# A change to a kernel

A Trainium2 kernel in raw Bass. Each change is traced through the code before it is run; then its result is given, and at the end why.

## The inputs

From the reference program:

~~~python
D_MODEL = 1024
BATCH = 1
SEQ = 256
DEPTH = 1
HEAD_DIM = 64
BLOCK_Q = 128
N_SB_HEADS = 4
DIL_PATTERNS = ((128, 1), (512, 4), (2048, 16))
N_DIL_GROUPS = len(DIL_PATTERNS)
N_DIL_HEADS = 4
N_FOX_HEADS = 4
N_DIFF_HEADS = 4
DIFF_QK_DIM = HEAD_DIM // 2
N_BRANCH = 4
BRANCH_WIDTH = 4 * HEAD_DIM
D_FF = 4 * D_MODEL
RMS_EPS = 1e-6
N_ALIBI = N_DIL_GROUPS * N_DIL_HEADS + N_DIFF_HEADS
SB_W = N_SB_HEADS * HEAD_DIM
DIL_W = N_DIL_GROUPS * N_DIL_HEADS * HEAD_DIM
FOX_W = N_FOX_HEADS * HEAD_DIM
DIFF_QK_W = N_DIFF_HEADS * 2 * DIFF_QK_DIM
DIFF_V_W = N_DIFF_HEADS * HEAD_DIM
GATE_W = N_BRANCH * D_MODEL
SPLIT_SIZES = (SB_W,) * 3 + (DIL_W,) * 3 + (FOX_W,) * 3 + (N_FOX_HEADS,) + (DIFF_QK_W, DIFF_QK_W, DIFF_V_W) + (GATE_W,)
D_IN = sum(SPLIT_SIZES)
SPLIT_OFFSETS = tuple(sum(SPLIT_SIZES[:i + 1]) for i in range(len(SPLIT_SIZES) - 1))
D_MIX = D_MODEL
ATTN_WIDTH = D_MIX // 2
CONV_WIDTH = D_MIX - ATTN_WIDTH
N_HEADS = 8
CONV_KERNEL = 31
MOBA_BLOCK = 256
def setup_inputs(seed=0):
    out = dict(first_inputs(seed))
    for name, value in second_inputs(seed + 1).items():
        if name != "x":
            out[name + "_2"] = value
    return out
def setup_inputs(seed=0):
    import zlib
    import numpy as np
    out = dict(_drawn_inputs(seed))
    spreads = {}
    factors = {'lambda_k1': 2.991,
     'lambda_q2': 5.798,
     'lambda_k2': 5.549,
     'norm1_g_2': 5.032,
     'glu_b_2': 5.659,
     'q_norm_g_2': 8.0,
     'k_norm_g_2': 8.0,
     'dw_b_2': 10.284,
     'conv_ln_g_2': 18.052,
     'conv_ln_b_2': 20.333,
     'norm2_g_2': 3.906}
    for name, (base, spread) in spreads.items():
        noise = np.random.default_rng([zlib.crc32(name.encode()), seed]).standard_normal(out[name].shape)
        drawn = base * np.exp(spread * noise) if base else spread * noise
        out[name] = __import__('jax').numpy.asarray(drawn.astype(out[name].dtype))
    for name, factor in factors.items():
        out[name] = (out[name] * factor).astype(out[name].dtype)
    return out
~~~

## The kernel

This version passes the check below. Parts that the changes do not touch are left out, as marked.

~~~python
import concourse.bass as bass
from concourse import mybir
from contextlib import ExitStack
F32 = mybir.dt.float32
F32R = mybir.dt.float32r
ALU = mybir.AluOpType
ACT = mybir.ActivationFunctionType
AX = mybir.AxisListType
D = 1024
S = 256
EPS = 1e-6
DFF1 = 4096
# ... lines 13 to 21 left out
CST = {}
def _layout():
# ... lines 24 to 30 stand in the diff
    n = 0
    for name, w in (("ident", 128), ("maskF", 256)):
# ... lines 33 to 43 left out
PAIRS = {0: [(0, "qk", 0, 0.125), (256, "qk", 2, 1.0)],
# ... lines 45 to 49 left out
         6: [(0, "qk", 16, 0.125), (256, "qk", 18, 1.0)],
         7: [(0, "v", 1024, None)],
# ... lines 52 to 58 stand in the diff
PLAIN = [(0, 0), (0, 1), (1, 0), (1, 1)]
def order1(c):
# ... lines 61 to 66 left out
def timetable1():
    bg = {s: [] for s in range(72)}
# ... lines 69 to 97 left out
    rank = {"wr": 0, "so": 0, "fq": 0, "nl": 0}
    for s in bg:
# ... lines 100 to 124 stand in the diff
        self.e = e
        self.had = {}
    def wait_ge(self, sem, v):
        if v > self.had.get(sem.num, 0):
            self.e.wait_ge(sem, v)
            self.had[sem.num] = v
# ... lines 131 to 137 stand in the diff
    N0, N1 = CST["_n0"], CST["_n1"]
    raw = sb("raw", [128, NRAW, 2048])
# ... lines 140 to 144 left out
    ys = sb("ys", [128, 2, D])
    par = sb("par", [128, NPAR])
    cst = sb("cst", [128, N0])
# ... lines 148 to 150 left out
    with ExitStack() as r2:
# ... lines 152 to 161 left out
        nlf = sb("nlf", [128, 2, 128], c=r1)
# ... lines 163 to 182 stand in the diff
        g2.close()
    b = [ctx.enter_context(nc.psum_tensor(f"b{i}", [128, 512], F32)) for i in range(3)]
# ... lines 185 to 187 left out
    bank = {0: b[0][:], 1: b[1][:], 2: b[2][:], 3: SS[:, 0:512], 4: SS[:, 512:1024],
            5: TT[:, 0:512], 6: TT[:, 512:1024], 7: OO[:]}
# ... lines 190 to 197 stand in the diff
    s_ut, s_rt, s_cp = sem("s_uturn"), sem("s_rturn"), sem("s_convpe")
    s_az, s_at, s_ap, s_l1, s_l2 = sem("s_a_scores"), sem("s_a_turn"), sem("s_a_pv"), sem("s_ln1"), sem("s_ln2")
    s_hi, s_xh, s_ev, s_sq = sem("s_whi"), sem("s_xhi"), sem("s_evac"), sem("s_squares")
# ... lines 201 to 220 stand in the diff
        return par[:, o + i:o + i + n]
    ident = cst[:, 0:128]
# ... lines 223 to 238 left out
    unit_of = {}
    def group(i, *tag):
        unit_of[tag] = i
# ... lines 242 to 299 left out
    def done(*tag):
        return groups[tag] + 1
# ... lines 302 to 310 left out
    RS = {key: i for i, key in enumerate(["r1", "d0", "d1", "r2", "r3", "r4", "q0", "q1", "q2", "q3", "l0", "l1", "r5"])}
# ... lines 312 to 322 left out
    stat_s = [stat(2) for _ in range(8)]
# ... lines 324 to 329 left out
    gg = stat(8)
# ... lines 331 to 340 stand in the diff
    def qk_tile(i):
# ... lines 342 to 344 left out
    def rope_buf(i):
        rt = (PT2, S2)[i % 2].rearrange("p a b -> p (a b)")
        return rt[:, 0:512], rt[:, 512:1024]
# ... lines 348 to 363 left out
    zbank, tbank, obank = {}, {}, {}
    block = ctx.enter_context(nc.Block())
    @block.sync
    def _(e):
# ... lines 368 to 381 left out
        e.dma_start(cst[:, 128:N0], cst_d[:, 128:N0]).then_inc(d_cs1, 16)
        e.dma_start(cs1[:], cst_d[:, N0:N0 + N1]).then_inc(d_cs1, 16)
        at = unit_of["up", 1, 0, 0]
        for i in range(NRAW, nu):
            if i == at:
                w.wait_ge(s_mix, 4)
# ... lines 388 to 393 stand in the diff
            w.wait_ge(s_res, 12 + k + 1)
            e.dma_start(o_v[:, t, 512 * n:512 * n + 512], xr[:, t, 512 * n:512 * n + 512]).then_inc(d_out, 16)
        w.wait_ge(d_out, 64)
    @block.tensor
    def _(e):
        w = Gate(e)
        gone = {}
        def clear(bk):
            if bk in gone:
                w.wait_ge(*gone[bk])
        def turn4(dst, src, n=4):
            for k in range(n):
                ins = e.transpose(dst[:, 128 * k:128 * k + 128], src[:, 128 * k:128 * k + 128], ident)
            return ins
        def turn_x(key, src, n=4):
# ... lines 409 to 616 left out
        gone[0], gone[1] = (s_ev, 35), (s_ev, 36)
# ... lines 618 to 653 left out
        def up(name, j, src, hi, lo, first, tail=None):
# ... lines 655 to 675 left out
        gone[1] = (s_gm, 14)
        gone[2] = (s_gm, 15)
        for j in range(8):
# ... lines 679 to 682 left out
            for t in range(2):
                w.wait_ge(s_up, 2 * j + t + 1)
                turn_x(("H", j, t), ust[:, j % 2, t, :])
# ... lines 686 to 692 stand in the diff
        def rturn(i):
            w.wait_ge(s_ra, i + 1)
            clear(5)
# ... lines 696 to 717 stand in the diff
            clear(bk)
            p = 64 * (h % 2)
            Z, q, k = bank[bk], qk2T[p:p + 64, h // 2, :], qk2T[p:p + 64, 4 + h // 2, :]
            e.matmul(Z[:, 0:128], q[:, 0:128], k[:, 0:128], start=True, stop=True)
            e.matmul(Z[:, 128:384], q[:, 128:256], k, start=True, stop=True).then_inc(s_az, 1)
            gone[bk] = (s_ae, h + 1)
        def at(h):
            bk = tbank["a", h] = next_t()
            w.wait_ge(s_ae, h + 1)
            clear(bk)
            turn4(bank[bk], S2[:, h % 3, :], 3).then_inc(s_at, 1)
            gone[bk] = (s_ac, h + 1)
        def ap(h):
            w.wait_ge(s_ev, 36 + 10)
            w.wait_ge(s_ac, h + 1)
            clear(2)
            P, v = PT2[:, h % 2, :], V2[:, :, 64 * h:64 * h + 64]
            e.matmul(bank[2][:, 0:64], P[:, 0:128], v[:, 0, :], start=True, stop=True)
            e.matmul(bank[2][:, 64:128], P[:, 128:256], v[:, 0, :], start=True, stop=False)
            e.matmul(bank[2][:, 64:128], P[:, 256:384], v[:, 1, :], start=False, stop=True).then_inc(s_ap, 1)
            gone[2] = (s_aw, h + 1)
        def stages2(s):
            for name, i in BG2[s]:
                if name == "gt":
                    ut(i, 1)
                elif name == "ut":
# ... lines 744 to 757 stand in the diff
                w.wait_ge(s_xl, X["N2", t, ui] + 1)
                if ui == 0 and i == 0:
                    clear(t)
                elif ui == 0:
                    w.wait_ge(s_ev, 36 + 2 * (i - 1) + t + 1)
                product(("p2", i, ui, t), Ahi, Alo, 4 * ui, t, lambda c0, t=t: bank[t], ui == 0, ui == 1)
                if i == 0 and q == 0:
# ... lines 765 to 794 stand in the diff
                w.wait_ge(s_xl, X["Y", t, 1] + 1)
                product(("wo2", 1, n, t), Bhi, Blo, 4, t, lambda c0, bk=bk: bank[bk], False, True)
# ... lines 797 to 814 left out
    def _(e):
        w = Gate(e)
        n_own = [0]
        def own(ins):
            ins.then_inc(s_act, 1)
            n_own[0] += 1
            return n_own[0]
# ... lines 822 to 836 left out
        def x_hi(key, src=None):
            hi, lo, kc0, t, nk = xplace(key)
            ph, _ = split_view(hi, lo, kc0, t, nk)
            if src is None:
                w.wait_ge(s_xt, XT[key] + 1)
                src = bank[xbank[key]][:, 0:128 * nk].rearrange("p (k q) -> p k q", k=nk)
            e.copy(ph, src).then_inc(s_xh, 1)
# ... lines 844 to 894 left out
        def x(n):
# ... lines 896 to 898 left out
            if kind == "diff":
                for c in range(2):
                    P = Sb[:, n % 2, m * c:m * c + m]
                    ins = e.activation(P, P, ACT.Exp, bias=stat_m[i][:, c:c + 1], accum_out=stat_s[i][:, c:c + 1])
            else:
                P = Sb[:, n % 2, 0:128 * blocks_of(n)]
# ... lines 905 to 977 left out
        def out_proj(name, norm, o):
            for n in range(2):
                for t in range(2):
                    after(name, 0, n, t)
# ... lines 982 to 987 stand in the diff
                    if (t, n) != (0, 0):
# ... lines 989 to 1025 left out
        def turn2(t, n):
            w.wait_ge(s_res, 4 + 2 * t + n + 1)
# ... lines 1028 to 1032 left out
                turn2(*PLAIN[k - 1])
        def evac2(i, t):
# ... lines 1035 to 1048 stand in the diff
            w.wait_ge(s_ut, t + 1)
            for k in range(4):
                ins = e.activation(ca[:, k, 128 * t:128 * t + 128], bank[tbank["u", 1, t]][:, 128 * k:128 * k + 128],
# ... lines 1052 to 1085 stand in the diff
            w.wait_ge(s_am, h + 1)
            w.wait_ge(s_at, h - 2)
            e.activation(P[:, 0:128], Z[:, 0:128], ACT.Exp, bias=nm[:, 0:1], accum_out=l[:, 0:1])
            e.activation(P[:, 128:384], Z[:, 128:384], ACT.Exp, bias=nm[:, 1:2], accum_out=l[:, 1:2]).then_inc(s_ae, 1)
        def ac(h):
# ... lines 1091 to 1110 stand in the diff
                if i == 0 and q == 0:
                    turn2(1, 1)
# ... lines 1113 to 1116 left out
                    evac2(i - 1, 1)
                if q == (2 if i == 0 else 3):
# ... lines 1119 to 1136 stand in the diff
            w.wait_ge(s_mm, done("g", j, 1, t))
            w.wait_ge(s_rs, RS["r5"] + 1)
            w.wait_ge(s_u2, 2 * (j - 1) + t + 1)
            e.activation(ys[:, t, 0:n], bank[1 + t][:, 0:n], ACT.Silu, scale=r5_[:, t:t + 1]).then_inc(s_sg, 1)
# ... lines 1141 to 1160 left out
    def _(e):
        w = Gate(e)
        n_own = [0]
        def own(ins):
            ins.then_inc(s_dve, 1)
            n_own[0] += 1
            return n_own[0]
# ... lines 1168 to 1182 left out
        def x_lo(key, src=None):
            hi, lo, kc0, t, nk = xplace(key)
            ph, pl = split_view(hi, lo, kc0, t, nk)
            if src is None:
                src = bank[xbank[key]][:, 0:128 * nk].rearrange("p (k q) -> p k q", k=nk)
            w.wait_ge(s_xh, X[key] + 1)
            e.tensor_tensor(pl, src, ph.bitcast(F32), ALU.subtract).then_inc(s_xl, 1)
# ... lines 1190 to 1194 left out
        def variance(key, v, src, count):
            e.tensor_scalar(v, src, 1.0 / count, EPS, ALU.mult, ALU.add).then_inc(s_var, 1)
# ... lines 1197 to 1232 left out
            e.tensor_tensor(Sb[:, h % 2, 0:384], bank[zbank["sb", h]][:, 0:384], c1("MB"), ALU.add).then_inc(s_sm, 1)
# ... lines 1234 to 1240 left out
            e.tensor_tensor(zm, zm, bank[tbank["sb", h]][:, 0:384], ALU.subtract).then_inc(s_su, 1)
# ... lines 1242 to 1244 left out
                ins = e.tensor_copy(ys[:, qb, 64 * h:64 * h + 64], bank[obank["sb", h]][:, 64 * qb:64 * qb + 64])
            ins.then_inc(s_so, 1)
        def z(n):
# ... lines 1248 to 1256 left out
            if kind == "dil":
                P = Sb[:, n % 2, 0:3 * m]
                for g in range(3):
                    ins = e.scalar_tensor_tensor(
                        out=P[:, m * g:m * g + m], in0=c1("DD", 384 * g + off, m), scalar=-SL_DIL[g][h],
                        in1=SS[:, m * g:m * g + m], op0=ALU.mult, op1=ALU.add)
            elif kind == "fox":
                w.wait_ge(s_fq, 1)
                P = Sb[:, n % 2, 0:m]
                ins = e.scalar_tensor_tensor(
# ... lines 1267 to 1407 left out
        def out_proj(name, norm, base, gain):
            for n in range(2):
                for t in range(2):
                    before(name, 0, n, t)
                    if name == "wo" and (n, t) == (0, 0):
                        gated(*last)
# ... lines 1414 to 1419 stand in the diff
                    w.wait_ge(s_mm, done(name, 1, n, t))
# ... lines 1421 to 1432 left out
        def tables():
            w.wait_ge(d_par2, 16)
            for qk in range(2):
                g = par2[:, 1024 + 64 * qk:1088 + 64 * qk]
                for t in range(2):
# ... lines 1438 to 1440 left out
                    ins = e.tensor_tensor(RT2[:, o + 32:o + 64], par2[:, 1312 + 64 * t:1344 + 64 * t], g[:, 0:32],
                                          ALU.mult)
            ins.then_inc(s_rr, 1)
        for j in range(8):
            for q, (ui, t) in enumerate(FIRST if j == 0 else PLAIN):
                before("up", j, ui, t)
                if j == 0 and q == 0:
                    gained(("N1", 1, 1), pcol("g_mlp", 4, 4))
# ... lines 1449 to 1457 stand in the diff
            for t in range(2):
                if j >= 2:
                    w.wait_ge(s_mm, done("dn", j - 2, 1, 1))
# ... lines 1461 to 1488 left out
        def r0(i):
            w1, w2 = rope_buf(i)
            w.wait_ge(s_rq, i + 1)
            k = own(e.tensor_reduce(rp8[i], w1.rearrange("p (h d) -> p h d", h=8), AX.X, ALU.add))
            w.wait_ge(s_dve, k)
            variance(f"q{i}", rpv[i], rp8[i], 64)
# ... lines 1495 to 1501 stand in the diff
            sA = RT2[:, of:of + 32].unsqueeze(1).broadcast_to([128, 8, 32])
            sB = RT2[:, of + 32:of + 64].unsqueeze(1).broadcast_to([128, 8, 32])
            w.wait_ge(s_rs, RS[f"q{i}"] + 1)
            k = own(e.tensor_tensor(o3_, o3_, rpr[i].unsqueeze(2).broadcast_to([128, 8, 64]), ALU.mult))
            w.wait_ge(s_dve, k)
# ... lines 1507 to 1553 stand in the diff
            nm = stat_m[h]
            w.wait_ge(s_az, h + 1)
            k = own(e.tensor_tensor(Zd, Zd, maskF[:, 128:256].unsqueeze(1).broadcast_to([128, 2, 128]), ALU.add))
# ... lines 1557 to 1573 stand in the diff
                    r0(i)
                elif name == "r1":
                    r1(i)
                elif name == "ug":
# ... lines 1578 to 1589 stand in the diff
                if i == 0 and q == 0:
                    turn2(1, 1)
# ... lines 1592 to 1615 stand in the diff
        def gate_up(j, t):
            n = 128 * HC2[j]
            w.wait_ge(s_mm, done("u", j, 1, t))
            w.wait_ge(s_sg, 2 * j + t + 1)
            w.wait_ge(s_rs, RS["r5"] + 1)
# ... lines 1621 to 1650 left out
    def _(e):
# ... lines 1652 to 1654 left out
        def root(key, r, v, n):
            w.wait_ge(s_var, RS[key] + 1)
            e.tensor_tensor(r, v, mhalf[:, 0:n], ALU.pow).then_inc(s_rs, 1)
# ... lines 1658 to 1660 left out
        for hf in range(2):
            for n in (1, 2):
                for t in range(2):
                    mx = ys[:, t, 512 * hf:512 * hf + 512]
                    sg = gates[:, t, 1024 * n + 512 * hf:1024 * n + 512 * hf + 512]
                    w.wait_ge(s_gm, 8 * hf + 2 * n + t + 1)
                    if n == 2:
                        w.wait_ge(s_pm, 4 * hf + t + 1)
# ... lines 1669 to 1675 stand in the diff
                xs = xr[:, t, 512 * n:512 * n + 512]
                w.wait_ge(s_sq, SQ["N2", t, n] + 1)
                w.wait_ge(s_xt, XT["N2", t, n] + 1)
# ... lines 1679 to 1697 stand in the diff
def _constants():
    import numpy as np
    q = np.arange(128)
    ident = np.eye(128, dtype=np.float32)
    tri = np.where(q[None, :] <= q[:, None], 0.0, NEG).astype(np.float32)
    maskF = np.concatenate([np.zeros((128, 128), np.float32), tri], axis=1)
    DDs = []
    for window, dil in ((128, 1), (512, 4), (2048, 16), (10 ** 9, 1)):
        blocks = []
        for qo, ko in ((0, 0), (128, 0), (128, 128)):
            dist = (q[:, None] + qo) - (q[None, :] + ko)
            ok = (dist >= 0) & (dist % dil == 0) & (dist <= window)
            blocks.append(np.where(ok, dist, 1e30).astype(np.float32))
        DDs.append(np.concatenate(blocks, axis=1))
    kk, qq = q[:, None], q[None, :]
    strict = np.where(kk < qq, 0.0, NEG).astype(np.float32)
    MB = np.concatenate([strict, np.zeros((128, 128), np.float32), strict], axis=1)
    UO = np.concatenate([(kk <= qq).astype(np.float32), np.ones((128, 128), np.float32)], axis=1)
    LG = (kk >= qq).astype(np.float32)
    return np.ascontiguousarray(np.concatenate([ident, maskF] + DDs + [MB, UO, LG], axis=1), dtype=np.float32)
def _rope():
# ... lines 1719 to 1722 left out
    cos, sin = np.cos(ang).astype(np.float32), np.sin(ang).astype(np.float32)
    c = np.concatenate([cos, cos], axis=1)
# ... lines 1725 to 1730 stand in the diff
    from concourse.bass_utils import run_bass_kernel_spmd
    a = {k: np.asarray(v) for k, v in inputs.items()}
    col = lambda v, n: v.reshape(n, 128).T
    row = lambda v: np.broadcast_to(v.reshape(1, -1), (128, v.size))
    dw = a["dw_w_2"][0].reshape(31, 4, 128).transpose(2, 1, 0).reshape(128, 124)
    par = np.concatenate([
# ... lines 1737 to 1750 stand in the diff
    for name, v in arrays.items():
        v = np.ascontiguousarray(v)
        ins["in_" + name] = v
        args.append(nc.dram_tensor("in_" + name, v.shape, mybir.dt.from_np(v.dtype), kind="ExternalInput").ap())
    args.append(nc.dram_tensor("out_0", (S, D), F32, kind="ExternalOutput").ap())
# ... lines 1756 to 1758 left out
~~~

## The check

Each version is built for the chip and then run in the instruction-level simulator with its race detector on. The run must end, and the outputs must be finite and agree with the reference within bounds. A version can fail by a data race, a semaphore race, a deadlock, NaN or inf, wrong values, a read of memory that it has not written, or a refusal by the build. The simulator fills memory that was never written with NaN and refuses most reads of bytes that still belong to an earlier tile. The race detector takes semaphore waits and drains, with what follows from them, as order. Queue order serves between TensorE's matmuls and transposes, except in the row-tile case below; on another engine it does not order a compute instruction's write after an earlier compute instruction's read, whatever the distance. It also counts as data races, when nothing orders them, two engines on one PSUM bank and 32-partition quadrant, reads included; two matmuls from different row tiles of one tiling mode into one bank and quadrant; and two Pool instructions in which different Q7 cores both read or both write the same 16 partitions, the cores being counted from each operand's start partition. A wait on an engine's compute instruction covers its earlier compute instructions. Most reads of SBUF or PSUM bytes last written under another tensor's name are refused, padding included.

## Change 1, to the kernel above

~~~diff
--- before.py
+++ after.py
@@ -24,7 +24,7 @@
     n = 0
     for name, w in (("g_mix", 8), ("g_mlp", 8), ("g_fin", 8), ("g_n1", 8), ("g_n2", 8), ("glu_b", 8),
                     ("dw_w", 124), ("dw_b", 4), ("ln_g", 4), ("ln_b", 4), ("b_f", 4), ("lam", 128),
-                    ("g_diff", 64)):
+                    ("g_diff", 64), ("dwb_ph", 4)):
         PAR[name] = (n, w)
         n += w
     PAR["_n"] = n
@@ -52,7 +52,7 @@
          8: [(0, "qk", 20, 32 ** -0.5), (256, "qk", 22, 1.0)],
          9: [(0, "v", 1280, None)]}
 QP = [(c, col, dst, sc) for c in range(10) for col, kind, dst, sc in PAIRS[c] if kind == "qk"]
-CH2 = [(2048, 512), (0, 512), (512, 512), (1536, 512), (1024, 512)]
+CH2 = [(2048, 512), (1536, 512), (0, 512), (512, 512), (1024, 512)]
 HC2 = [4, 4, 4, 4, 4, 2]
 W_ACC = {(0, 0): 3, (1, 0): 4, (0, 1): 7, (1, 1): 0}
 FIRST = [(0, 0), (1, 0), (0, 1), (1, 1)]
@@ -100,25 +100,20 @@
         bg[s].sort(key=lambda x: rank.get(x[0], 1))
     return bg
 def timetable2():
-    bg = {s: [] for s in range(40)}
+    bg = {s: [] for s in range(24)}
     bg[2] += [("gt", 0)]
     bg[3] += [("gs", 0)]
     bg[4] += [("gt", 1)]
     bg[5] += [("gs", 1)]
-    for i, a in enumerate((7, 8, 12, 13)):
+    bg[7] += [("ut", 0)]
+    bg[8] += [("ut", 1), ("ug", 0)]
+    bg[9] += [("ug", 1)]
+    for i, a in enumerate((11, 12, 15, 16)):
         bg[a].append(("r0", i))
         bg[a + 2].append(("r1", i))
-        bg[a + (4 if i < 3 else 5)].append(("r2", i))
-    bg[15].insert(0, ("ut", 0))
-    bg[16].insert(0, ("ut", 1))
-    bg[16].append(("ug", 0))
-    bg[17].insert(0, ("ug", 1))
-    for m in range(16):
-        bg[18 + m].append(("cv", m))
-    for h in range(8):
-        a = 18 + 2 * (h // 2)
-        for k, name in enumerate(("az", "am", "at", "ac", "ap", "aw")):
-            bg[a + k].append((name, h))
+        bg[a + 4].append(("r2", i))
+    for s in range(10, 21):
+        bg[s].append(("cv", 2))
     return bg
 class Gate:
     def __init__(self, e):
@@ -131,7 +126,7 @@
 def program(nc, *args):
     with ExitStack() as ctx:
         build(nc, ctx, *args)
-def build(nc, ctx, x_d, w_in, w_br, w_out, w_up, w_dn, w_in2, w_out2, w_g2, w_u2, w_d2, par_d, par2_d, cst_d, out_d):
+def build(nc, ctx, x_d, w_in, w_br, w_out, w_up, w_dn, w_in2, w_out2, w_g2, w_u2, w_d2, par_d, par2_d, cst_d, tw_d, out_d):
     def sb(name, shape, dt=F32, c=ctx):
         return c.enter_context(nc.sbuf_tensor(name, shape, dt))
     NPAR = PAR["_n"]
@@ -163,20 +158,23 @@
         nsq = sb("nsq", [128, 256], c=r1)
         r1.close()
         r3 = ExitStack()
-        hhi = sb("hhi", [128, 2, 4, S], F32R, c=r3)
-        hlo = sb("hlo", [128, 2, 4, S], F32R, c=r3)
+        r4 = ExitStack()
+        hhi = sb("hhi", [128, 2, 4, S], F32R, c=r4)
+        hlo = sb("hlo", [128, 2, 4, S], F32R, c=r4)
+        r4.close()
+        tw = sb("tw", [128, 3, 2048], c=r3)
+        odd = sb("odd", [128, 2, 144], c=r3)
         ust = sb("ust", [128, 2, 2, 512], c=r3)
         V2 = sb("V2", [128, 2, 512], c=r3)
         tg = sb("tg", [128, 2, 512], c=r3)
-        cv = sb("cv", [128, 6, S], c=r3)
-        dg = sb("dg", [128, 6, 128], c=r3)
         rope = sb("rope", [128, 2, 256], c=r3)
         r3.close()
         gap.close()
         g2 = ExitStack()
         qk2T = sb("qk2T", [128, 8, S], c=g2)
         par2 = sb("par2", [128, 1024 + 128 + 256], c=g2)
-        ch = sb("ch", [128, 4, 288], c=g2)
+        ch = sb("ch", [128, 2, 288], c=g2)
+        hp = sb("hp", [128, 4, 144], c=g2)
         ca = sb("ca", [128, 4, S], c=g2)
         PT2 = sb("PT2", [128, 2, 512], c=g2)
         S2 = sb("S2", [128, 3, 384], c=g2)
@@ -190,8 +188,8 @@
     def sem(name):
         return ctx.enter_context(nc.semaphore(name))
     d_raw = [sem(f"d_raw{i}") for i in range(NRAW)]
-    d_x0, d_x1, d_par, d_cst, d_cs1, d_par2, d_out = [
-        sem(n) for n in ("d_x0", "d_x1", "d_par", "d_cst", "d_cs1", "d_par2", "d_out")]
+    d_x0, d_x1, d_par, d_cst, d_cs1, d_par2, d_tw, d_tw3, d_hp, d_out = [
+        sem(n) for n in ("d_x0", "d_x1", "d_par", "d_cst", "d_cs1", "d_par2", "d_tw", "d_tw3", "d_hp", "d_out")]
     s_mm, s_xt, s_tp = sem("s_mm"), sem("s_xt"), sem("s_tp")
     s_sz, s_sc, s_spv = sem("s_sb_scores"), sem("s_sb_sums"), sem("s_sb_pv")
     s_z, s_zd, s_t, s_o, s_fc = sem("s_scores"), sem("s_scores_half"), sem("s_pturn"), sem("s_pv"), sem("s_fsum")
@@ -201,20 +199,19 @@
     s_lx, s_tpa, s_sl, s_sx = sem("s_lamexp"), sem("s_pair_act"), sem("s_sb_ln"), sem("s_sb_exp")
     s_e, s_pc, s_fl, s_sig, s_up = sem("s_exp"), sem("s_pcopy"), sem("s_fln"), sem("s_sigmoid"), sem("s_relu2")
     s_gs, s_rq, s_q2, s_ae, s_ac = sem("s_glusig"), sem("s_rsq"), sem("s_qk2"), sem("s_a_exp"), sem("s_a_copy")
-    s_cm, s_cf, s_ln, s_sg, s_u2 = sem("s_convmul"), sem("s_convfin"), sem("s_lnsilu"), sem("s_silu"), sem("s_gateup")
+    s_aw, s_ln, s_sg, s_u2 = sem("s_a_write"), sem("s_lnsilu"), sem("s_silu"), sem("s_gateup")
     s_act = sem("s_act_step")
     s_lo, s_xg, s_xl, s_var, s_lam = sem("s_wlo"), sem("s_xgain"), sem("s_xlo"), sem("s_var"), sem("s_lam")
     s_f, s_tpd, s_sm, s_ss, s_su, s_so = [
         sem(n) for n in ("s_flogit", "s_pair_dve", "s_sb_mask", "s_sb_soft", "s_sb_sub", "s_sb_out")]
     s_zf, s_m, s_cb, s_w, s_fm, s_fq, s_nl = [
         sem(n) for n in ("s_bias", "s_max", "s_combine", "s_write", "s_fmin", "s_fcum", "s_nlf")]
-    s_dn, s_gm, s_mix, s_res, s_dg, s_rr, s_r1 = [
-        sem(n) for n in ("s_diffnorm", "s_gated", "s_mixed", "s_resid", "s_diag", "s_ropetab", "s_roped")]
-    s_ug, s_rv, s_am, s_aw, s_ca, s_lv = [
-        sem(n) for n in ("s_glu", "s_r4", "s_a_max", "s_a_write", "s_convdve", "s_lnnorm")]
+    s_dn, s_gm, s_mix, s_res, s_rr, s_ra = [
+        sem(n) for n in ("s_diffnorm", "s_gated", "s_mixed", "s_resid", "s_ropetab", "s_roped")]
+    s_ug, s_rv, s_am, s_al, s_ca, s_cf, s_lv = [
+        sem(n) for n in ("s_glu", "s_r4", "s_a_max", "s_a_recip", "s_convdve", "s_convfin", "s_lnnorm")]
     s_dve = sem("s_dve_step")
-    s_rs, s_pm, s_pg, s_pad, s_ra, s_pa = [
-        sem(n) for n in ("s_rsqrt", "s_mixadd", "s_gfin", "s_pad", "s_ropeadd", "s_convadd")]
+    s_rs, s_pm, s_pg, s_pad = [sem(n) for n in ("s_rsqrt", "s_mixadd", "s_gfin", "s_pad")]
     s_pool = sem("s_pool_step")
     def pcol(name, i=0, n=1):
         o, w = PAR[name]
@@ -331,10 +328,11 @@
     rp8, rpv, rpr = [stat(8) for _ in range(4)], [stat(8) for _ in range(4)], [stat(8) for _ in range(4)]
     bs, mv, lnv, lnr = [[stat(n) for _ in range(2)] for n in (6, 2, 1, 1)]
     RT, RT2 = rope[:, 0, :], rope[:, 1, :]
-    diag = [V2[:, i // 4, 128 * (i % 4):128 * (i % 4) + 128] for i in range(8)] + [dg[:, i, :] for i in range(6)]
-    apart = [j for j in range(31) if j % 3 == 2 or j >= 27]
-    on_pe = [(3, j) for j in range(31)] + [(2, j) for j in apart]
-    muls = [(j, k) for j in range(31) for k in (1, 2) if j and j not in apart]
+    NT, NSH = 4, 16
+    cph = ca[:, 2:4, :].rearrange("p k t -> p (k t)").rearrange("p (i u) -> p i u", i=NT)
+    cdv = ust[:, 1, 0, :].rearrange("p (k t) -> p k t", k=2)
+    co = ust[:, 0, :, :].rearrange("p a b -> p (a b)").rearrange("p (k t) -> p k t", k=4)
+    NBK = {0: 1, 1: 2}
     BG1, BG2 = timetable1(), timetable2()
     x_v = x_d.rearrange("(t p) d -> p t d", p=128)
     o_v = out_d.rearrange("(t p) d -> p t d", p=128)
@@ -388,6 +386,10 @@
                 w.wait_ge(s_pm, 8)
                 w.wait_ge(s_xl, X["M", 1, 1] + 1)
                 e.dma_start(par2[:], par2_d).then_inc(d_par2, 16)
+            if i == unit_of["p2", 3, 0, 0]:
+                w.wait_ge(s_mm, done("dn", 7, 1, 1))
+                for q in range(3):
+                    e.dma_start(tw[:, q, :], tw_d[:, 2048 * q:2048 * q + 2048]).then_inc(d_tw, 16)
             load(i)
         for k in range(4):
             t, n = k // 2, k % 2
@@ -686,7 +688,7 @@
         down("dn", 7, "H", True, lambda k: k and turn_res("N2", *((0, 0), (0, 1), (1, 0))[k - 1]))
         def ut(i, c):
             bk = tbank["u", c, i] = next_t()
-            w.wait_ge(s_ev, 36 + (6 if c == 0 else 0) + i + 1)
+            w.wait_ge(s_ev, 36 + (2 if c == 0 else 0) + i + 1)
             clear(bk)
             turn4(bank[bk], ys[:, i, 512 * c:512 * c + 512]).then_inc(s_ut, 1)
             gone[bk] = (s_gs, i + 1) if c else (s_ug, i + 1)
@@ -696,22 +698,21 @@
             turn4(bank[5], rope_buf(i)[0]).then_inc(s_rt, 1)
             gone[5] = (s_q2, i + 1)
         def conv(m):
+            i = m // 4
             if m == 0:
+                w.wait_ge(s_pad, 1)
                 w.wait_ge(s_ug, 2)
-                w.wait_ge(s_pad, 1)
-                w.wait_ge(s_dg, 14)
+                w.wait_ge(d_hp, 64)
+                w.wait_ge(d_tw, 48)
                 clear(7)
-            for jt in range(4 * m, min(4 * m + 4, len(on_pe))):
-                k, jj = on_pe[jt]
-                if jt < len(diag):
-                    tap = diag[jt]
-                else:
-                    tap = dg[:, (jt - len(diag)) % 6, :]
-                    w.wait_ge(s_dg, jt + 1)
-                o = bank[7][:, 0:256] if k == 3 else bank[7][:, 256:512]
-                e.matmul(o, tap, ch[:, k, jj:jj + 256], start=(k, jj) in ((3, 0), (2, 2)),
-                         stop=jj == 30).then_inc(s_cp, 1)
-            gone[7] = (s_cf, 2)
+            if m == 12:
+                w.wait_ge(d_tw3, 16)
+            for j in range(4 * (m % 4), 4 * (m % 4) + 4):
+                ins = e.matmul(bank[7][:, 128 * i:128 * i + 128], tw[:, i % 3, 128 * j:128 * j + 128],
+                               hp[:, i, j:j + 128], start=j == 0, stop=j == NSH - 1)
+            if m % 4 == 3:
+                ins.then_inc(s_cp, 1)
+                gone[7] = (s_cf, 1)
         def az(h):
             bk = zbank["a", h] = 3 + h % 2
             w.wait_ge(s_q2, 4)
@@ -744,14 +745,6 @@
                     ut(i, 0)
                 elif name == "r2":
                     rturn(i)
-                elif name == "cv":
-                    conv(i)
-                elif name == "az":
-                    az(i)
-                elif name == "at":
-                    at(i)
-                elif name == "ap":
-                    ap(i)
         gone[0], gone[1] = gone[W_ACC[1, 1]], (s_up, 15)
         for i in range(5):
             for q, (ui, t) in enumerate(FIRST if i == 0 else PLAIN):
@@ -765,30 +758,50 @@
                     turn_res("N2", 1, 1)
                 stages2(4 * i + q)
         gone[0], gone[1] = (s_ev, 45), (s_ev, 46)
-        for s in range(20, 34):
-            stages2(s)
+        stages2(20)
+        for k in range(9):
+            if k < 8:
+                az(k)
+            if k < 6:
+                conv(2 * k)
+            if k:
+                at(k - 1)
+            if k < 6:
+                conv(2 * k + 1)
+            if k:
+                ap(k - 1)
         for t in range(2):
             key = ("Y", t, 0)
             xbank[key] = next_t()
             w.wait_ge(s_aw, 8)
             turn_x(key, ys[:, t, 0:512])
-        for t in range(2):
+        for m in range(12, 16):
+            conv(m)
+        def ln_turn(p):
+            bk = NBK[p]
+            clear(bk)
             w.wait_ge(s_ca, 2)
-            w.wait_ge(s_cf, 2)
-            clear(t)
-            for k in range(4):
-                ins = e.transpose(bank[t][:, 128 * k:128 * k + 128], ca[:, k, 128 * t:128 * t + 128], ident)
+            for k in range(2):
+                e.transpose(bank[bk][:, 128 * k:128 * k + 128], cdv[:, k, 128 * p:128 * p + 128], ident)
+            w.wait_ge(s_cf, 1)
+            for i in range(NT):
+                q = 64 * (p ^ (i % 2))
+                ins = e.transpose(bank[bk][:, 256 + 64 * i:320 + 64 * i], cph[q:q + 64, i, :], ident[q:q + 64, q:q + 64])
             ins.then_inc(s_l1, 1)
-        for t in range(2):
-            w.wait_ge(s_lv, t + 1)
-            turn4(bank[t], ys[:, t, 512:1024]).then_inc(s_l2, 1)
-            gone[t] = (s_ln, t + 1)
+        def ln_back(p):
+            w.wait_ge(s_lv, p + 1)
+            turn4(bank[NBK[p]], ys[:, p, 512:1024]).then_inc(s_l2, 1)
+            gone[NBK[p]] = (s_ln, p + 1)
         for n in range(2):
             for t in range(2):
                 bk = W_ACC[t, n]
                 w.wait_ge(s_xl, X["Y", t, 0] + 1)
                 clear(bk)
                 product(("wo2", 0, n, t), Bhi, Blo, 0, t, lambda c0, bk=bk: bank[bk], True, False)
+                if n == 0:
+                    ln_turn(t)
+        for p in range(2):
+            ln_back(p)
         for t in range(2):
             for n in range(2):
                 bk = W_ACC[t, n]
@@ -982,6 +995,8 @@
                     if name == "wo" and (n, t) == (1, 0):
                         x_hi(("M", 0, 1))
                         x_hi(("M", 1, 1))
+            if name == "wo2":
+                ln_silu()
             for t in range(2):
                 for n in range(2):
                     after(name, 1, n, t)
@@ -1035,14 +1050,11 @@
             w.wait_ge(s_mm, done("p2", i, 1, t))
             w.wait_ge(s_rv, 1)
             r = r4_[:, t:t + 1]
-            if i in (0, 3):
+            if i in (0, 1):
                 o = ys[:, t, 512:1024] if i == 0 else ys[:, t, 0:512]
-            elif i in (1, 2):
-                o = ust[:, 0, t, :]
-                if i == 2:
-                    w.wait_ge(s_ra, t + 1)
+            elif i in (2, 3):
+                o = ust[:, i - 2, t, :]
             else:
-                w.wait_ge(s_cp, 8)
                 o = V2[:, t, :]
             e.mul(o, bank[t], r).then_inc(s_ev, 1)
         def gs(t):
@@ -1052,34 +1064,20 @@
                                    ACT.Sigmoid, bias=pcol("glu_b", 4 + k))
             ins.then_inc(s_gs, 1)
         def r0(i):
-            w.wait_ge(s_ev, 36 + 2 + i + 1)
+            w.wait_ge(s_ev, 36 + 4 + i + 1)
             w.wait_ge(s_rt, i - 1)
-            e.activation(rope_buf(i)[0], ust[:, 0, i % 2, :], ACT.Square).then_inc(s_rq, 1)
+            e.activation(rope_buf(i)[0], ust[:, i // 2, i % 2, :], ACT.Square).then_inc(s_rq, 1)
         def r2(i):
             qk, t = i // 2, i % 2
             w.wait_ge(s_rt, i + 1)
             e.mul(qk2T[:, 4 * qk:4 * qk + 4, 128 * t:128 * t + 128], bank[5].rearrange("p (k q) -> p k q", k=4),
                   0.125 if qk == 0 else 1.0).then_inc(s_q2, 1)
-        n_mul = [0]
-        def conv(m):
-            if m == 0:
-                w.wait_ge(s_ug, 2)
-                w.wait_ge(s_pad, 1)
-            for j in range(2 * m, min(2 * m + 2, 31)):
-                for k in (1, 2):
-                    src = ch[:, k, j:j + 256]
-                    wc = pcol("dw_w", 31 * k + j)
-                    if j == 0:
-                        e.activation(ca[:, k, :], src, ACT.Identity, bias=pcol("dw_b", k), scale=wc).then_inc(s_cm, 1)
-                    elif j not in apart:
-                        i = n_mul[0]
-                        w.wait_ge(s_pa, i - 4)
-                        e.mul(cv[:, i % 5, :], src, wc).then_inc(s_cm, 1)
-                        n_mul[0] += 1
-            if m == 11:
-                w.wait_ge(s_cp, len(on_pe))
-                e.activation(ca[:, 3, :], bank[7][:, 0:256], ACT.Identity, bias=pcol("dw_b", 3)).then_inc(s_cf, 1)
-                e.copy(ch[:, 3, 0:256], bank[7][:, 256:512]).then_inc(s_cf, 1)
+        def phases():
+            w.wait_ge(s_pad, 1)
+            w.wait_ge(s_ug, 2)
+            for k in range(2):
+                e.dma_start(hp[64:128, 2 * k, 0:143], odd[0:64, k, 0:143]).then_inc(d_hp, 16)
+                e.dma_start(hp[0:64, 2 * k + 1, 0:143], odd[64:128, k, 0:143]).then_inc(d_hp, 16)
         def am(h):
             Z, P = bank[zbank["a", h]], S2[:, h % 3, :]
             nm, l = stat_m[h], stat_s[h]
@@ -1091,20 +1089,22 @@
             w.wait_ge(s_at, h + 1)
             w.wait_ge(s_ap, h - 1)
             e.copy(PT2[:, h % 2, 0:384], bank[tbank["a", h]][:, 0:384]).then_inc(s_ac, 1)
+        def aw(h):
+            w.wait_ge(s_ap, h + 1)
+            w.wait_ge(s_al, h + 1)
+            w.wait_ge(s_ut, 4)
+            e.mul(ys[:, 0, 64 * h:64 * h + 64], bank[2][:, 0:64], stat_s[h][:, 0:1])
+            e.mul(ys[:, 1, 64 * h:64 * h + 64], bank[2][:, 64:128], stat_s[h][:, 1:2]).then_inc(s_aw, 1)
         def stages2(s):
             for name, i in BG2[s]:
                 if name == "gs":
                     gs(i)
+                elif name == "ug" and i == 1:
+                    phases()
                 elif name == "r0":
                     r0(i)
                 elif name == "r2":
                     r2(i)
-                elif name == "cv":
-                    conv(i)
-                elif name == "am":
-                    am(i)
-                elif name == "ac":
-                    ac(i)
         for i in range(5):
             for q, (ui, t) in enumerate(plain_order(i == 0)):
                 after("p2", i, ui, t)
@@ -1119,18 +1119,29 @@
                     evac2(i, 0)
                 stages2(4 * i + q)
         evac2(4, 1)
-        for s in range(20, 34):
-            stages2(s)
+        stages2(20)
+        for k in range(9):
+            if k < 8:
+                am(k)
+            if k == 5:
+                w.wait_ge(s_cp, 1)
+                e.dma_start(tw[:, 0, :], tw_d[:, 3 * 2048:4 * 2048]).then_inc(d_tw3, 16)
+            if k:
+                ac(k - 1)
+                aw(k - 1)
         x_hi(("Y", 0, 0))
         x_hi(("Y", 1, 0))
-        for t in range(2):
-            w.wait_ge(s_l2, t + 1)
-            for k in range(4):
-                ins = e.activation(ch[:, k, 128 * t:128 * t + 128], bank[t][:, 128 * k:128 * k + 128], ACT.Silu,
-                                   bias=pcol("ln_b", k), scale=pcol("ln_g", k))
-            ins.then_inc(s_ln, 1)
-            w.wait_ge(s_ln, t + 1)
-            x_hi(("Y", t, 1), ch[:, :, 128 * t:128 * t + 128])
+        def ln_silu():
+            for p in range(2):
+                w.wait_ge(s_l2, p + 1)
+                for k in range(4):
+                    ins = e.activation(co[:, k, :].rearrange("p (u r) -> p r u", r=2)[:, p, :],
+                                       bank[NBK[p]][:, 128 * k:128 * k + 128], ACT.Silu, bias=pcol("ln_b", k),
+                                       scale=pcol("ln_g", k))
+                ins.then_inc(s_ln, 1)
+            w.wait_ge(s_ln, 2)
+            for t in range(2):
+                x_hi(("Y", t, 1), co[:, :, 128 * t:128 * t + 128])
         out_proj("wo2", "N3", o5)
         def silu(j, t):
             n = 128 * HC2[j]
@@ -1414,6 +1425,11 @@
                     if name == "wo" and (n, t) == (1, 0):
                         x_lo(("M", 0, 1))
                         x_lo(("M", 1, 1))
+                    if name == "wo2" and (n, t) == (1, 0):
+                        ln()
+            if name == "wo2":
+                for t in range(2):
+                    x_lo(("Y", t, 1), co[:, :, 128 * t:128 * t + 128])
             for t in range(2):
                 for n in range(2):
                     before(name, 1, n, t)
@@ -1449,9 +1465,6 @@
                     stats("r2", o2, SQ["N1", 1, 1] + 1)
             if j == 2:
                 tables()
-            if 3 <= j < 7:
-                for i in range(8 * (j - 3), min(8 * (j - 3) + 8, len(diag))):
-                    e.tensor_scalar(diag[i], ident, pcol("dw_w", 93 + i), None, ALU.mult).then_inc(s_dg, 1)
             if j:
                 for n, t in PLAIN:
                     before("dn", j - 1, n, t)
@@ -1495,7 +1508,7 @@
         def r1(i):
             qk, t = i // 2, i % 2
             w1, w2 = rope_buf(i)
-            o3_ = ust[:, 0, t, :].rearrange("p (h d) -> p h d", h=8)
+            o3_ = ust[:, qk, t, :].rearrange("p (h d) -> p h d", h=8)
             w13, w23 = w1.rearrange("p (h d) -> p h d", h=8), w2.rearrange("p (h d) -> p h d", h=8)
             of = (qk * 2 + t) * 64
             cA = RT[:, of:of + 64].unsqueeze(1).broadcast_to([128, 8, 64])
@@ -1507,47 +1520,49 @@
             w.wait_ge(s_rr, 1)
             e.tensor_tensor(w13, o3_, cA, ALU.mult)
             e.tensor_tensor(w23[:, :, 0:32], o3_[:, :, 32:64], sA, ALU.mult)
-            e.tensor_tensor(w23[:, :, 32:64], o3_[:, :, 0:32], sB, ALU.mult).then_inc(s_r1, 1)
+            k = own(e.tensor_tensor(w23[:, :, 32:64], o3_[:, :, 0:32], sB, ALU.mult))
+            w.wait_ge(s_dve, k)
+            e.tensor_tensor(w1, w1, w2, ALU.add).then_inc(s_ra, 1)
         def ug(t):
             w.wait_ge(s_ut, 2 + t + 1)
             w.wait_ge(s_gs, t + 1)
             w.wait_ge(s_pad, 1)
-            for k in range(4):
-                ins = e.scalar_tensor_tensor(
-                    out=ch[:, k, 30 + 128 * t:158 + 128 * t], in0=bank[tbank["u", 0, t]][:, 128 * k:128 * k + 128],
+            src = bank[tbank["u", 0, t]]
+            for k in range(2):
+                e.scalar_tensor_tensor(
+                    out=ch[:, k, 30 + 128 * t:158 + 128 * t], in0=src[:, 128 * k:128 * k + 128],
                     scalar=pcol("glu_b", k), in1=ca[:, k, 128 * t:128 * t + 128], op0=ALU.add, op1=ALU.mult)
+            u0 = 15 + 64 * t
+            for k in range(2):
+                a = src[:, 256 + 128 * k:384 + 128 * k].rearrange("p (u r) -> p r u", r=2)
+                g = ca[:, 2 + k, 128 * t:128 * t + 128].rearrange("p (u r) -> p r u", r=2)
+                bias = pcol("glu_b", 2 + k)
+                for i, p in ((2 * k, 0), (2 * k + 1, 64)):
+                    e.scalar_tensor_tensor(
+                        out=hp[p:p + 64, i, u0:u0 + 64], in0=a[p:p + 64, 0, :], scalar=bias[p:p + 64, :],
+                        in1=g[p:p + 64, 0, :], op0=ALU.add, op1=ALU.mult)
+                ins = e.scalar_tensor_tensor(out=odd[:, k, u0:u0 + 64], in0=a[:, 1, :], scalar=bias, in1=g[:, 1, :],
+                                             op0=ALU.add, op1=ALU.mult)
             ins.then_inc(s_ug, 1)
-        part = cv[:, 5, :]
-        k_part = [0]
-        def conv(m):
-            for j in range(2 * m, min(2 * m + 2, 31)):
-                x0, x1_ = ch[:, 0, j:j + 256], ch[:, 1, j:j + 256]
+        n_tap = [0]
+        k_tap = [0, 0]
+        def conv(n):
+            for i in range(n_tap[0], min(n_tap[0] + n, 62)):
+                j, k = i // 2, i % 2
+                x = ch[:, k, j:j + 256]
+                tap = pcol("dw_w", 31 * k + j)
+                w.wait_ge(s_dve, k_tap[k])
                 if j == 0:
                     w.wait_ge(s_ug, 2)
-                    k = own(e.tensor_scalar(ca[:, 0, :], x0, pcol("dw_w", 0), pcol("dw_b", 0), ALU.mult, ALU.add))
+                    k_tap[k] = own(e.tensor_scalar(ca[:, k, :], x, tap, pcol("dw_b", k), ALU.mult, ALU.add))
+                elif j < 30:
+                    k_tap[k] = own(e.scalar_tensor_tensor(out=ca[:, k, :], in0=x, scalar=tap, in1=ca[:, k, :],
+                                                          op0=ALU.mult, op1=ALU.add))
                 else:
-                    w.wait_ge(s_dve, k_part[0])
-                    k = own(e.scalar_tensor_tensor(out=ca[:, 0, :], in0=x0, scalar=pcol("dw_w", j), in1=ca[:, 0, :],
-                                                   op0=ALU.mult, op1=ALU.add))
-                if j == 2:
-                    k = own(e.tensor_scalar(part, x1_, pcol("dw_w", 31 + j), None, ALU.mult))
-                elif j in apart:
-                    w.wait_ge(s_dve, k_part[0])
-                    k = own(e.scalar_tensor_tensor(out=part, in0=x1_, scalar=pcol("dw_w", 31 + j), in1=part,
-                                                   op0=ALU.mult, op1=ALU.add))
-                k_part[0] = k
-                for jt in range(2 * j, min(2 * j + 2, len(on_pe))):
-                    if jt >= len(diag):
-                        k_, jj = on_pe[jt]
-                        q = (jt - len(diag)) % 6
-                        w.wait_ge(s_cp, jt - 6 + 1)
-                        e.tensor_scalar(dg[:, q, :], ident, pcol("dw_w", 31 * k_ + jj), None, ALU.mult).then_inc(s_dg, 1)
-        def conv_end():
-            w.wait_ge(s_dve, k_part[0])
-            w.wait_ge(s_pa, len(muls))
-            e.tensor_tensor(ca[:, 1, :], ca[:, 1, :], part, ALU.add).then_inc(s_ca, 1)
-            w.wait_ge(s_cf, 2)
-            e.tensor_tensor(ca[:, 2, :], ca[:, 2, :], ch[:, 3, 0:256], ALU.add).then_inc(s_ca, 1)
+                    ev = lambda a: a.rearrange("p (u r) -> p r u", r=2)
+                    e.scalar_tensor_tensor(out=cdv[:, k, :].rearrange("p (r u) -> p r u", r=2), in0=ev(x), scalar=tap,
+                                           in1=ev(ca[:, k, :]), op0=ALU.mult, op1=ALU.add).then_inc(s_ca, 1)
+            n_tap[0] += n
         def am(h):
             Z = bank[zbank["a", h]]
             Zd = Z.rearrange("p (a b) -> p a b", a=2)[:, :, 0:128]
@@ -1557,17 +1572,9 @@
             w.wait_ge(s_dve, k)
             e.tensor_reduce(nm[:, 0:1], Z[:, 0:128], AX.X, ALU.max, negate=True)
             e.tensor_reduce(nm[:, 1:2], Z[:, 128:384], AX.X, ALU.max, negate=True).then_inc(s_am, 1)
-        k_al = {}
         def at(h):
             w.wait_ge(s_ae, h + 1)
-            k_al[h] = own(e.reciprocal(stat_s[h], stat_s[h]))
-        def aw(h):
-            o = bank[2][:, 0:128].rearrange("p (a d) -> p a d", a=2)
-            w.wait_ge(s_ap, h + 1)
-            w.wait_ge(s_dve, k_al[h])
-            w.wait_ge(s_ut, 4)
-            e.tensor_tensor(ys[:, :, 64 * h:64 * h + 64], o, stat_s[h].unsqueeze(2).broadcast_to([128, 2, 64]),
-                            ALU.mult).then_inc(s_aw, 1)
+            e.reciprocal(stat_s[h], stat_s[h]).then_inc(s_al, 1)
         def stages2(s):
             for name, i in BG2[s]:
                 if name == "r0":
@@ -1578,12 +1585,6 @@
                     ug(i)
                 elif name == "cv":
                     conv(i)
-                elif name == "am":
-                    am(i)
-                elif name == "at":
-                    at(i)
-                elif name == "aw":
-                    aw(i)
         for i in range(5):
             for q, (ui, t) in enumerate(FIRST if i == 0 else PLAIN):
                 before("p2", i, ui, t)
@@ -1592,24 +1593,30 @@
                     k_x = stats2()
                 stages2(4 * i + q)
         before("wo2", 0, 0, 0)
-        for s in range(20, 34):
-            stages2(s)
-        conv_end()
+        stages2(20)
+        for k in range(9):
+            if k < 8:
+                am(k)
+            conv(5)
+            if k:
+                at(k - 1)
         x_lo(("Y", 0, 0))
         x_lo(("Y", 1, 0))
-        k_mv = []
-        for t in range(2):
-            w.wait_ge(s_l1, t + 1)
-            k = own(e.bn_stats(bs[t], bank[t]))
-            w.wait_ge(s_dve, k)
-            k = own(e.bn_aggr(mv[t], bs[t]))
-            w.wait_ge(s_dve, k)
-            variance(f"l{t}", lnv[t], mv[t][:, 1:2], 1)
-        for t in range(2):
-            w.wait_ge(s_rs, RS[f"l{t}"] + 1)
-            e.tensor_scalar(ys[:, t, 512:1024], bank[t], mv[t][:, 0:1], lnr[t], ALU.subtract, ALU.mult).then_inc(s_lv, 1)
-        for t in range(2):
-            x_lo(("Y", t, 1), ch[:, :, 128 * t:128 * t + 128])
+        w.wait_ge(s_cp, NT)
+        e.tensor_tensor(cph, bank[7].rearrange("p (i u) -> p i u", i=NT),
+                        pcol("dwb_ph", 0, NT).unsqueeze(2).broadcast_to([128, NT, 128]), ALU.add).then_inc(s_cf, 1)
+        def ln():
+            for p in range(2):
+                w.wait_ge(s_l1, p + 1)
+                k = own(e.bn_stats(bs[p], bank[NBK[p]]))
+                w.wait_ge(s_dve, k)
+                k = own(e.bn_aggr(mv[p], bs[p]))
+                w.wait_ge(s_dve, k)
+                variance(f"l{p}", lnv[p], mv[p][:, 1:2], 1)
+            for p in range(2):
+                w.wait_ge(s_rs, RS[f"l{p}"] + 1)
+                e.tensor_scalar(ys[:, p, 512:1024], bank[NBK[p]], mv[p][:, 0:1], lnr[p], ALU.subtract,
+                                ALU.mult).then_inc(s_lv, 1)
         ends.pop(groups["wo2", 0, 0, 0] - 1, None)
         w.wait_ge(s_dve, k_x)
         out_proj("wo2", "N3", 8, "g_n2")
@@ -1669,7 +1676,9 @@
                     e.tensor_tensor(mx, mx, sg, ALU.add).then_inc(s_pm, 1)
         root("r2", r2_, smx["r2"][1], 2)
         w.wait_ge(s_mix, 4)
-        e.memset(ch[:, :, 0:30], 0.0).then_inc(s_pad, 1)
+        e.memset(ch[:, :, 0:30], 0.0)
+        e.memset(odd[:, :, 0:15], 0.0)
+        e.memset(hp[:, :, 0:15], 0.0).then_inc(s_pad, 1)
         w.wait_ge(d_par2, 16)
         for t in range(2):
             for n in range(2):
@@ -1679,19 +1688,8 @@
                 e.tensor_tensor(xs, xs, par2[:, 512 * n:512 * n + 512], ALU.mult).then_inc(s_pg, 1)
         root("r3", r3_, smx["r3"][1], 2)
         root("r4", smx["r4"][2], smx["r4"][1], 2)
-        def rope_add(i):
-            w1, w2 = rope_buf(i)
-            w.wait_ge(s_r1, i + 1)
-            e.tensor_tensor(w1, w1, w2, ALU.add).then_inc(s_ra, 1)
-        for i in (0, 2):
+        for i in range(4):
             root(f"q{i}", rpr[i], rpv[i], 8)
-            root(f"q{i + 1}", rpr[i + 1], rpv[i + 1], 8)
-            rope_add(i)
-            rope_add(i + 1)
-        for i, (j, k) in enumerate(muls):
-            w.wait_ge(s_cm, 2 + i + 1)
-            w.wait_ge(s_pa, i)
-            e.tensor_tensor(ca[:, k, :], ca[:, k, :], cv[:, i % 5, :], ALU.add).then_inc(s_pa, 1)
         for t in range(2):
             root(f"l{t}", lnr[t], lnv[t], 1)
         root("r5", r5_, smx["r5"][1], 2)
@@ -1725,6 +1723,23 @@
     s = np.concatenate([-sin, sin], axis=1)
     lay = lambda a: a.reshape(2, 128, 64).transpose(1, 0, 2).reshape(128, 128)
     return lay(c), lay(s)
+def _phases(v):
+    import numpy as np
+    c = v[:, 256:].reshape(-1, 4, 64)
+    return np.concatenate([c, c], axis=2).transpose(0, 2, 1)
+def _shifts(dw):
+    import numpy as np
+    c = dw[:, 256:].reshape(31, 4, 64)
+    m = np.zeros((2, 64, 4, 16, 2, 64), np.float32)
+    ch = np.arange(64)
+    for i in range(4):
+        for s in range(16):
+            for r in range(2):
+                for p in range(2):
+                    if 0 <= 2 * s + r - p <= 30:
+                        a, b = (r, p) if i % 2 == 0 else (1 - r, 1 - p)
+                        m[a, ch, i, s, b, ch] = c[2 * s + r - p, i]
+    return m.reshape(128, 4 * 16 * 128)
 def kernel(**inputs):
     import numpy as np
     import concourse.bacc as bacc
@@ -1737,14 +1752,15 @@
         col(a["mix_norm_g"], 8), col(a["mlp_norm_g"], 8), col(a["final_norm_g"], 8), col(a["norm1_g_2"], 8),
         col(a["norm2_g_2"], 8), col(a["glu_b_2"], 8), dw, col(a["dw_b_2"], 4), col(a["conv_ln_g_2"], 4),
         col(a["conv_ln_b_2"], 4), row(a["b_forget"]), row(a["lambda_q1"]), row(a["lambda_q2"]),
-        row(a["lambda_k1"]), row(a["lambda_k2"]), row(a["diff_norm_g"])], axis=1)
+        row(a["lambda_k1"]), row(a["lambda_k2"]), row(a["diff_norm_g"]),
+        _phases(a["dw_b_2"][0, None])[0]], axis=1)
     cosT, sinT = _rope()
     par2 = np.concatenate([row(a["final_norm_g"]), row(a["q_norm_g_2"]), row(a["k_norm_g_2"]), cosT, sinT], axis=1)
     arrays = {
         "x": a["x"][0], "w_in": a["w_in"][0], "w_br": a["w_branch"][0].reshape(1024, 1024), "w_out": a["w_out"][0],
         "w_up": a["w_up"][0], "w_dn": a["w_down"][0], "w_in2": a["w_in_2"][0], "w_out2": a["w_out_2"][0],
         "w_g2": a["w_gate_2"][0], "w_u2": a["w_up_2"][0], "w_d2": a["w_down_2"][0],
-        "par": par, "par2": par2, "cst": _constants(),
+        "par": par, "par2": par2, "cst": _constants(), "tw": _shifts(a["dw_w_2"][0]),
     }
     nc = bacc.Bacc("TRN2", target_bir_lowering=False, num_devices=1)
     args, ins = [], {}
~~~

### Trace

1. Hunks in order.
- `PAR` gains `dwb_ph` (4 columns).
- `CH2` swaps chunk order: gate, a, q, k, v.
- `timetable2`: ut 7/8, ug 8/9, r0 11/12/15/16, cv 10..20; attention leaves the table.
- `build` gains `tw_d`.
- SBUF: `tw` over closed `hhi`/`hlo`; `odd`, `hp` new; `cv`, `dg` gone; `ch` halved.
- Semaphores: `d_tw`, `d_tw3`, `d_hp`, `s_al` new; `s_cm`, `s_dg`, `s_r1`, `s_pa` gone.
- Views `cph` (`ca[:, 2:4]`), `cdv` (`ust[:, 1, 0]`), `co` (`ust[:, 0]`), `NBK` banks 1, 2.
- Sync: three `tw` loads.
- PE: `ut` wait, new `conv` into bank 7, attention loop, `ln_turn`, `ln_back`.
- ACT: `evac2`, `r0`, `phases`, `aw`, reload of `tw[:, 0]`, `ln_silu`.
- DVE: `r1`, `ug`, `conv`, `at`, `cph` write, `ln`.
- Pool: two more memsets; rope and conv adds removed.
- Host: `_phases`, `_shifts`.

2. Space. In r3, before: 16384 + 6144 + 3072 = 25600 bytes. After: 24576 + 1152 = 25728, so +128. In g2, 4608 becomes 2304 + 2304. `par` grows 16 bytes. The total cannot be formed from the printed lines; the growth is small.

3. Does `tw` overwrite live `hhi`/`hlo`? The loads follow `w.wait_ge(s_mm, done("dn", 7, 1, 1))`, the last down group. PE waits `d_tw` 48, the full count of three DMAs. The r1 tensors under slab 2 and under `odd` are in lines left out; the `odd` memset sits behind `s_mix` 4.

4. `s_ev` counts: `evac2(i, t)` gives 36 + 2i + t + 1.
- `ut(0, 0)` waits 39 = evac2(1, 0), slot 7. `ut(1, 0)` waits 40 = evac2(1, 1), slot 8. Both write `ys[:, t, 0:512]` under `i in (0, 1)`.
- `r0(0..3)` wait 41..44, which are evac2(2,0), (2,1), (3,0), (3,1), writing `ust[:, 0, 0]`, `[0, 1]`, `[1, 0]`, `[1, 1]`; this matches `ust[:, i // 2, i % 2]`.
- The dropped `s_ra` wait guarded reuse of `ust[:, 0]`, and k now has its own slab. The dropped `s_cp` 8 guarded `diag` inside `V2`, which no longer exists.
The slot at which `evac2(i - 1, 1)` is issued is left out.

5. Is `hp` fully written? Matmuls read `hp[:, i, j:j + 128]`, j up to 15, so columns 0..142. Pool zeroes 0:15. `ug` writes 15:79 (t=0) and 79:143 (t=1) on partitions 0:64 for even i and 64:128 for odd i. `phases` fills the other halves, 0:143, from `odd`, after `s_pad` 1 and `s_ug` 2. PE waits `s_ug` 2 and `d_hp` 64 for four DMAs. Column 143 is never read. In each `scalar_tensor_tensor` one input is PSUM and the operands share start partition p, which is legal.

6. Rope. `r1` waits `s_dve` k before `w1 + w2`. Buffer reuse at i=2: ACT `r0(2)` waits `s_rt` 1, which follows `s_ra` 1; DVE `r0(2)` waits `s_rq` 3, so the new `w2` writes come after the earlier add. In slot 15 the list holds `r2 0` before `r0 2`, both waiting only on PE's `rturn(0)` of that slot, so no cycle forms.

7. DVE taps: 11 × 2 = 22, then 9 × 5 = 45, capped at 62. Tap j=0 waits `s_ug` 2 before overwriting `ca[:, k]`. Tap j=30 writes `cdv` after `s_dve` reaches a tap issued later than `r1(2)`, covering those reads. `s_ca` ends at 2, the value PE waits for.

8. Attention loop, cycle? k=0: az(0), conv(0), conv(1). k=1: at(0) needs `s_ae` 1 from ACT am(0); ap(0) needs `s_ac` 1, issued after ACT am(1), which needs DVE am(1) and az(1), already issued. aw(0) needs `s_al` 1 from DVE at(0). k=4: ap(3) clears bank 2 on `s_aw` 3, issued in ACT trip 3. k=8: ap(7), aw(7), `s_aw` 8. Every wait points backwards. ACT at k=5 waits `s_cp` 1 from conv(3), issued at k=1, which covers all reads of `tw[:, 0]`; conv(12) waits `d_tw3` 16.

9. Bank 7: groups i=0..3 write columns 128i, each `start=j == 0`, one after another. The Trainium skill, "PSUM — Partial Sum Buffer", states that `first_mm` clears bits and not data, so finished groups survive. DVE reads bank 7 after `s_cp` 4; `gone[7] = (s_cf, 1)` guards the later `W_ACC[0, 1]` use. The `cph` write follows `ug`'s reads through the `s_ug` 2 wait.

10. `ln_turn(0)`, bank 1. It is reached: `clear(1)` is `s_ev` 46, `s_ca` 2 and `s_cf` 1 come from DVE work placed before `out_proj("wo2", ...)`. With `q = 64 * (p ^ (i % 2))`:
- i=0: q=0, `cph[0:64, 0, :]`, `ident[0:64, 0:64]`, out `bank[1][:, 256:320]`.
- i=1: q=64, `cph[64:128, 1, :]`, `ident[64:128, 64:128]`, out `[:, 320:384]`.
- i=2: q=0, out `[:, 384:448]`. i=3: q=64, out `[:, 448:512]`.
Each contracts over 64 partitions and writes all 128 output partitions. The Trainium skill, "TensorE: Matmul & The Clock Gate", states that a transpose is a MATMUL and that its row tile is the start partition of the operands. So rows 0, 64, 0, 64 alternate within one tiling mode, into one bank and all four quadrants. Is there a wait between them? `w.wait_ge(s_cf, 1)` stands before the loop and the only increment, `s_l1`, after it. The Trainium skill, "PSUM — Partial Sum Buffer", says different row tiles may not access one bank at the same time without software synchronisation; disjoint columns do not help. The check excludes queue order across row tiles. By contrast `az` alternates `p = 64 * (h % 2)` but also its bank, `3 + h % 2`. Transposes i=0 and i=1 form a race.

11. The rest. `ln_turn(1)` repeats this in bank 2 with rows 64, 0, 64, 0. `ln()` waits `s_l1`, `ln_back` waits `s_lv`, `ln_silu` waits `s_l2` and then `s_ln` 2 before `x_hi` reads `co`. `_shifts`: output token 2u+p, tap 2s+r−p reads padded position 2(u+s)+r, matching the 15 zero columns per phase. `_phases` gives (128, 4), and `tw` precedes the output in the argument order.

12. Weighing. No build refusal, unwritten read or wait cycle shows in the printed lines before `ln_turn`. The row-tile conflict in bank 1 depends on no timing, since no semaphore separates the four transposes on any schedule. The run is expected to stop there with a data race on PSUM.

Verdict before the run: it fails with a data race (chance of passing: 7 in 100).

### Result

The version failed with a data race.

~~~text
PsumBankConflict: PSUM bank conflict (core 0): PE WRITE(b1) and the earlier PE WRITE(b1) both use PSUM bank 1, partitions 0-31, and nothing orders them: the earlier instruction is PE instruction #2650 and engine PE is only synchronized with PE instructions through #2635. PSUM collision: two Tensor Engine matmuls from different row tiles (stationary operands at SBUF partitions 0 and 64, tiling mode 64x128) write the same PSUM bank quadrant (partitions 0-127 and 0-127) without ordering. The PE array runs different row tiles of one tiling mode concurrently; on trn2 this is NRT error 1004 (PSUM_COLLISION) at 4 or more fp32 columns per matmul and silently wrong sums at 1-2 columns.
Prior Instruction I-3510 :  PE Matmult wait:S[s_convfin]>=1 out=[dt.float32@b1_set+256:[[512, 128], [1, 64]]] in=[dt.float32@cst_set:[[384, 64], [1, 64]], dt.float32@ca_set+512:[[1024, 64], [1, 128]]] start_tensor_calc=True stop_tensor_calc=True is_transpose=True tile_size=(64, 128) tile_position=(0, 0) 
Current Instruction I-3511 :  PE Matmult out=[dt.float32@b1_set+320:[[512, 128], [1, 64]]] in=[dt.float32@cst_set+24640:[[384, 64], [1, 64]], dt.float32@ca_set+66176:[[1024, 64], [1, 128]]] start_tensor_calc=True stop_tensor_calc=True is_transpose=True tile_size=(64, 128) tile_position=(64, 0) 
~~~

## Why change 1 failed

Another version passed the same check. Against the failing version:

~~~diff
--- before.py
+++ after.py
@@ -786,7 +786,8 @@
             w.wait_ge(s_cf, 1)
             for i in range(NT):
                 q = 64 * (p ^ (i % 2))
-                ins = e.transpose(bank[bk][:, 256 + 64 * i:320 + 64 * i], cph[q:q + 64, i, :], ident[q:q + 64, q:q + 64])
+                ins = e.matmul(bank[bk][:, 256 + 64 * i:320 + 64 * i], cph[:, i, :], ident[:, q:q + 64],
+                               start=True, stop=True)
             ins.then_inc(s_l1, 1)
         def ln_back(p):
             w.wait_ge(s_lv, p + 1)
~~~

The fault is the transpose loop in `ln_turn`. With `q = 64 * (p ^ (i % 2))` and p=0, trip i=0 takes `cph[0:64, 0, :]` and `ident[0:64, 0:64]` and writes columns 256:320 of bank 1. That is I-3510, `tile_position=(0, 0)`. Trip i=1 takes partitions 64:128 and writes columns 320:384. That is I-3511, `tile_position=(64, 0)`. Both have `tile_size=(64, 128)` and write partitions 0-127. I-3510 carries the `s_convfin` wait, I-3511 carries none, and `s_l1` is raised only after the loop.

The deciding rule is that different row tiles of one tiling mode may not write one bank and quadrant without ordering between them. It stands in the message and agrees with the rule that step 10 cited.

The repair replaces the transpose with `e.matmul(..., cph[:, i, :], ident[:, q:q + 64], start=True, stop=True)`. Both operands start at partition 0 and span 128 rows, so there is one row tile and queue order suffices. Identity columns q:q+64 select the same 64 rows, so the same values are selected. This is a cure.

A chip would be harmed too: each write is 64 fp32 columns, and the message reports error 1004 at 4 or more.

The trace in hindsight. Step 10 decided it: rows 0 and 64, outputs 256:320 and 320:384, bank 1, no wait between them, all as the message prints. One clause of step 6 is false: in slot 15 ACT `r0(2)` does not wait only on `rturn(0)`, it also waits `s_ev` 43, as step 4 counted. That count comes from `evac2(3, 0)`, and the passing version shows that no cycle forms. Steps 2, 3 and 4 rested on left-out lines and said so: the space total, the tensors under `tw` and `odd`, the slot of `evac2(i - 1, 1)`. The failing run got past the build, and the version differing only in this transpose passed, which settles those doubts for the check. Step 11's repeat in bank 2, rows 64, 0, 64, 0, is not run; it comes from the same line, so the passing version does not have it.

To carry over. When a change adds TensorE matmuls or transposes whose operands are partition slices, list each instruction's start partition and output bank. Instructions of one tiling mode with different row starts into one bank and quadrant need a semaphore wait or an explicit drain between them, even at disjoint columns.
